# A change to a kernel

A Trainium2 kernel in raw Bass. Each change is traced through the code before it is run; then its result is given, and at the end why.

## The inputs

From the reference program:

~~~python
D_MODEL = 1024
BATCH = 1
SEQ = 256
DEPTH = 1
HEAD_DIM = 64
W_BR = D_MODEL // 2
N_BRANCH = 3
H_A = W_BR // HEAD_DIM
MOBA_BLOCK = 256
MOBA_TOPK = 3
MOBA_QCHUNK = 32
DIL_PAIRS = ((128, 1), (512, 4), (2048, 16))
N_DIL = len(DIL_PAIRS)
H_B = W_BR // HEAD_DIM
DIL_QCHUNK = 64
H_C = W_BR // HEAD_DIM
KV_C = 2
SWA_WINDOW = 128
N_BUCKETS = 32
REL_MAX_DIST = 2048
H_TOT = H_A + N_DIL * H_B + H_C
OFF_A = 0
OFF_B = H_A
OFF_C = H_A + N_DIL * H_B
EPS = 1e-6
NEG_INF = -1e30
SPLIT_SIZES = ([W_BR] * 4
               + [N_DIL * W_BR] * 3 + [W_BR]
               + [W_BR, KV_C * HEAD_DIM, KV_C * HEAD_DIM, W_BR]
               + [N_BRANCH * D_MODEL])
C_IN = int(sum(SPLIT_SIZES))
SPLIT_POINTS = [int(v) for v in np.cumsum(SPLIT_SIZES)[:-1]]
D_MIX = D_MODEL
ATTN_HEADS = (D_MIX // 2) // HEAD_DIM
ATTN_DIM = ATTN_HEADS * HEAD_DIM
CONV_DIM = D_MIX - ATTN_DIM
CONV_K = 3
IDX_HEADS = 8
IDX_DIM = 64
IDX_SCALE = (IDX_DIM ** -0.5) * (IDX_HEADS ** -0.5)
def setup_inputs(seed=0):
    out = dict(first_inputs(seed))
    for name, value in second_inputs(seed + 1).items():
        if name != "x":
            out[name + "_2"] = value
    return out
def setup_inputs(seed=0):
    import zlib
    import numpy as np
    out = dict(_drawn_inputs(seed))
    spreads = {}
    factors = {'ln_g': 3.984,
     'qk_g': 5.259,
     'sinks': 56.136,
     'norm1_g_2': 8.825,
     'q_norm_g_2': 64.0,
     'k_norm_g_2': 64.0,
     'kidx_norm_g_2': 48.888,
     'norm2_g_2': 8.0,
     'w_router_2': 3.931,
     'router_bias_2': 8.0,
     'w1_2': 3.971,
     'w3_2': 3.718,
     'w2_2': 3.7,
     'ws1_2': 3.541,
     'ws3_2': 3.36,
     'ws2_2': 3.353}
    for name, (base, spread) in spreads.items():
        noise = np.random.default_rng([zlib.crc32(name.encode()), seed]).standard_normal(out[name].shape)
        drawn = base * np.exp(spread * noise) if base else spread * noise
        out[name] = __import__('jax').numpy.asarray(drawn.astype(out[name].dtype))
    for name, factor in factors.items():
        out[name] = (out[name] * factor).astype(out[name].dtype)
    return out
~~~

## The kernel

This version passes the check below. Parts that the changes do not touch are left out, as marked.

~~~python
import math
import numpy as np
import concourse.bass as bass
from concourse import mybir
from contextlib import ExitStack
F32 = mybir.dt.float32
F32R = mybir.dt.float32r
I32 = mybir.dt.int32
ALU = mybir.AluOpType
ACT = mybir.ActivationFunctionType
AX = mybir.AxisListType
P = 128
TOK = 256
NT = TOK // P
DM = 1024
KT = DM // P
HD = 64
W_BR = 512
WK = W_BR // P
# ... lines 20 to 22 left out
N_EXP = 64
ED = 256
FT = ED // P
TOP_KEYS = 64
TOPK_STEPS = 1 + 2 * TOP_KEYS // 8 + 2
SCALE = HD ** -0.5
# ... lines 29 to 31 left out
NREL_PAD = 384
CH = 512
N_ADA = 6 * DM // CH
C_ID, C_CAUS, C_FREQ, C_TRI, C_IOTA, C_THR_ROW = 0, 128, 384, 392, 520, 648
C_COL, C_EXP, C_THR, C_N = 776, 777, 778, 779
# ... lines 37 to 71 left out
        for hf in range(2):
# ... lines 73 to 79 left out
    for it in steps:
        if it[0] in SPLIT_OF and (SPLIT_OF[it[0]], it[1]) not in jobs:
            jobs.append((SPLIT_OF[it[0]], it[1]))
    s = []
    for it in steps:
# ... lines 85 to 89 left out
        if it[0] not in SPLIT_OF and it[0] != "branch":
            continue
        nxt = None
        last_gate = it[0] == "proj" and CHUNKS[it[1]][0] == "gate" and CHUNKS[it[1]][3] % (2 * CH) == CH
        if (it[0] in SPLIT_OF and it[-1] == NT - 1 and not last_gate) or (it[0] == "branch" and it[2:] == (1, 1)):
# ... lines 95 to 170 left out
RING = 2
JOBS, JOB = [], {}
# ... lines 173 to 177 left out
for _at, _it in enumerate(SCHEDULE):
    _key = weights_used(_it)
    if _key:
# ... lines 181 to 185 left out
        LAST_AT[JOB[_key]] = _at
for _j in FIRST_AT:
    assert _j < RING or FIRST_AT[_j] > LAST_AT[_j - RING], (JOBS[_j], JOBS[_j - RING])
SPLITS = [k for k in JOBS if k[0] not in ("w_ada", "w_branch")]
for _key in (("shared_up",), ("shared_down",)):
    JOB[_key] = len(JOBS)
    JOBS.append(_key)
RING_OFFSET = (RING - 1 - JOB["shared_up",]) % RING
BANKED = [it for it in SCHEDULE if it[0] in SPLIT_OF or it[0] == "branch"]
RESULTS = [it[1:] if it[0] == "drain" else it for it in SCHEDULE if it[0] not in SPLIT_OF and it[0] != "branch"]
USE = {it: n for n, it in enumerate(BANKED)}
HEADS = [it[1] for it in SCHEDULE if it[0] == "score"]
UNITS = [(n, g) for n in HEADS for g in range(len(units_of(n)) if n < 24 else 1)]
UNIT = {ng: u for u, ng in enumerate(UNITS)}
# ... lines 200 to 222 left out
BODY = 4
UP, DOWN = 2 * KT * ED, FT * DM
N_SMALL = 15
N_LATE = 6
NV = 2 * N_EXP
MAX_WORK = N_EXP + TOK * 8 // (P + 1)
def build(nc, a, out):
    ctx = ExitStack()
    with ctx:
        def sb(name, shape, dt=F32, stack=ctx):
            return stack.enter_context(nc.sbuf_tensor(name, shape, dt))
        sems = {}
        def S(name):
            if name not in sems:
                sems[name] = ctx.enter_context(nc.semaphore(name))
            return sems[name]
# ... lines 239 to 245 stand in the diff
        ln_g = sb("ln_g_cols", [P, 3, KT])
        qk_g = sb("qk_g_cols", [P, 6])
        q_scale = sb("q_scale", [P, 3])
# ... lines 249 to 261 left out
        ring = sb("ring", [P, RING, 4096], F32, attention)
# ... lines 263 to 266 left out
        L = sb("logits", [P, 2, 3, 386], F32, attention)
# ... lines 268 to 272 left out
        first = ExitStack()
# ... lines 274 to 278 left out
        O = sb("O", [P, 2, NT, W_BR], F32, first)
# ... lines 280 to 286 left out
        operands = ExitStack()
        raw = sb("raw_weights", [P, 2, UP + DOWN], F32, operands)
        early = ExitStack()
        xT = sb("xT", [P, KT, TOK], F32, early)
# ... lines 291 to 307 stand in the diff
        x = sb("x", [P, NT, DM], F32, second)
        routing = ExitStack()
        w_router = sb("w_router", [P, KT, N_EXP], F32, routing)
        rbias = sb("router_bias", [P, N_EXP], F32, routing)
        rarg = sb("rarg", [P, 2, NT, N_EXP], F32, routing)
        rexp = sb("rexp", [P, 2, NT, N_EXP], F32, routing)
        sig = sb("sig", [P, NT, N_EXP], F32, routing)
# ... lines 315 to 321 stand in the diff
        place = sb("place", [NV, 1], F32, routing)
        order = sb("order", [NV, NV], F32, routing)
        top8 = sb("top8", [P, 2, 8], F32, routing)
# ... lines 325 to 333 left out
        R = sb("rows2", [P, NT, 26, HD], F32, mixer)
# ... lines 335 to 347 left out
        routing.close()
        moe = ExitStack()
# ... lines 350 to 357 stand in the diff
        moe.close()
        second.close()
        operands.close()
        raw_flat = raw[:, :, :].rearrange("p r n -> p (r n)")
        bank = [ctx.enter_context(nc.psum_tensor(f"bank{i}", [P, 512], F32)) for i in range(8)]
        proj_b, score_b, flip_b, value_b, turn_b = bank[0:2], bank[2:4], bank[4:6], bank[6], bank[7]
        wide_b = [turn_b, score_b[0]]
        acc_b, up_b, y_b = bank[0:4], bank[4:6], bank[6:8]
        hidden_b, turned_b = bank[4], bank[5]
        gather_b = [y_b[0], y_b[1], hidden_b, turned_b]
        block = ctx.enter_context(nc.Block())
        def view(j, kind):
            if kind == "down":
                return raw_flat[:, RING * 4096:RING * 4096 + DOWN].rearrange("p (f n) -> p f n", f=FT)
            slot = ring[:, (j + RING_OFFSET) % RING, :]
            if kind == "k8":
                return slot.rearrange("p (k n) -> p k n", k=KT)
            if kind == "k4":
                return slot.rearrange("p (k n) -> p k n", k=WK)
# ... lines 377 to 385 left out
        def raw_up(buf, kh, m):
            return buf[:, UP // 2 * m:UP // 2 * (m + 1)].rearrange("p (k n) -> p k n", k=KT)[:, 4 * kh:4 * kh + 4, :]
        def bank_taken(eng, n):
            eng.wait_ge(S(f"bank_free_{n % 2}"), n // 2 + 1)
        def job_ready(eng, j):
            eng.wait_ge(S(f"ring_loaded_{j % RING}"), 16 * (2 if JOBS[j][0] == "shared_up" else 1)
                        + 16 * sum(1 for i in range(j % RING, j, RING)))
        @block.sync
        def _(sp):
            d_rows = "(p k) n -> p k n"
            def load(j):
                kind, arg = JOBS[j][0], JOBS[j][1:]
                done = S(f"ring_loaded_{j % RING}")
                if j >= RING:
                    if kind == "shared_down":
                        sp.wait_ge(S("bank_full"), len(BANKED))
                    last = LAST_STEP.get(j - RING, ("none",))
                    if last[0] == "ada":
                        sp.wait_ge(S("ada_summed"), last[1] + 1)
                    elif last[0] == "branch":
                        sp.wait_ge(S("bank_full"), USE[last] + 1)
                    elif last[0] == "split":
                        sp.wait_ge(S("w_lo"), PIECES * (SPLITS.index(last[1:3]) + 1))
                if kind == "w_in":
                    _, c0, w, _ = CHUNKS[arg[0]]
                    src = a["w_in"][0].rearrange(d_rows, k=KT)[:, :, c0:c0 + w]
                    sp.dma_start(view(j, "kv" if w == 256 else "k8"), src).then_inc(done, 16)
                elif kind == "w_in_2":
                    _, c0, w, _ = CHUNKS2[arg[0]]
                    src = a["w_in_2"][0].rearrange(d_rows, k=KT)[:, :, c0:c0 + w]
                    sp.dma_start(view(j, "kiwi" if w == 72 else "k8"), src).then_inc(done, 16)
                elif kind == "w_ada":
                    src = a["w_ada_2"][0].rearrange(d_rows, k=KT)[:, :, CH * arg[0]:CH * arg[0] + CH]
                    sp.dma_start(view(j, "k8"), src).then_inc(done, 16)
                elif kind == "w_branch":
                    src = a["w_branch"][0, arg[0]].rearrange("(k p) n -> p k n", p=P)
                    sp.dma_start(view(j, "k4"), src).then_inc(done, 16)
                elif kind == "w_out":
                    src = a["w_out"][0].rearrange("(k p) n -> p k n", p=P)[:, :, CH * arg[0]:CH * arg[0] + CH]
                    sp.dma_start(view(j, "k8"), src).then_inc(done, 16)
                elif kind == "w_out_2":
                    src = a["w_out_2"][0].rearrange("(k p) n -> p k n", p=P)[:, :, CH * arg[0]:CH * arg[0] + CH]
# ... lines 428 to 435 left out
            for it in SCHEDULE:
# ... lines 437 to 443 left out
                if it[0] == "score" and it[1] < 24:
                    for g, (_, _, _, _, row) in enumerate(units_of(it[1])):
# ... lines 446 to 450 left out
                        if u >= BIAS_SLOTS:
                            sp.wait_ge(S("logits"), u - BIAS_SLOTS + 1)
                        src = bass.AP(rel_dram.tensor, row * NREL_PAD, [[1, P], [1, 2 * P]])
                        sp.dma_start(bias[:, u % BIAS_SLOTS, :], src).then_inc(S(f"bias_loaded_{u % BIAS_SLOTS}"), 16)
                if weights_used(it) == JOBS[at]:
                    load(at)
# ... lines 457 to 473 stand in the diff
                    sp.dma_start(raw[:, r % 2][:, UP // 2 * m:UP // 2 * (m + 1)].unsqueeze(1), src)\
# ... lines 475 to 480 stand in the diff
                with sp.If(n_work > r - 1):
                    if r >= 2:
                        sp.wait_ge(S("down_lo"), 2 * (r - 1))
                    load_entry(r, r)
            with sp.Fori(1, -(-(MAX_WORK + 1) // BODY)) as m:
                for r in range(BODY):
                    i = m * BODY + r
                    with sp.If(n_work > i - 1):
                        sp.wait_ge(S("down_lo"), 2 * i - 2)
# ... lines 490 to 495 left out
        def _(gp):
# ... lines 497 to 509 left out
            for it in RESULTS:
# ... lines 511 to 514 left out
                if it[0] == "start":
# ... lines 516 to 528 left out
                    for i, s in enumerate((2, 5)):
                        gp.dma_start(gate_bc[:, i, :], a["b_ada_2"][0:1, s * DM:(s + 1) * DM].to_broadcast([P, DM])).then_inc(small, 16)
                if it == ("norm", 0):
                    bank_taken(gp, USE["out1", 1, 1])
                    late = S("late_loaded")
                    gp.dma_start(pos_i[:, :], a["positions_2"][0].rearrange("(t p) -> p t", p=P)).then_inc(late, 16)
                    for j in range(3):
                        gp.dma_start(conv_w[:, j, :], a["conv_w_2"][0, j].rearrange("(k p) -> p k", p=P)).then_inc(late, 16)
                    gp.dma_start(w_router[:, :, :], a["w_router_2"][0].rearrange("(p k) n -> p k n", k=KT)).then_inc(late, 16)
                    gp.dma_start(rbias[:, :], a["router_bias_2"].to_broadcast([P, N_EXP])).then_inc(late, 16)
# ... lines 539 to 544 stand in the diff
                if nth >= 1:
                    act.wait_ge(S("x_rstd"), nth)
                    act.wait_ge(S("x_scaled"), nth)
                act.activation(spare[:, 0:DM], x[:, t, :], ACT.Square, accum_out=msum[:, 0:1]).then_inc(S("x_squared"), 1)
# ... lines 549 to 559 left out
            for it in RESULTS:
# ... lines 561 to 658 left out
                if it[0] == "turn2":
                    for g in range(4):
                        for t in range(NT):
                            act.wait_ge(S("turned"), TURN[it + (g, t)] + 1)
                            nb = 4 if g < 3 else 1
                            act.activation(T2[:, 4 * g:4 * g + nb, t * P:(t + 1) * P],
                                           turn_b[:, 0:P * nb].rearrange("p (b n) -> p b n", b=nb), ACT.Copy,
                                           scale=SCALE if g == 0 else 1.0).then_inc(S("turn_free"), 1)
# ... lines 667 to 686 left out
                if it[0] == "flip":
# ... lines 688 to 690 left out
                    for g in range(ng):
# ... lines 692 to 694 left out
                            act.wait_ge(S("value_product"), 2 * (i - 1))
                        act.activation(PT[:, i % 2, g, :], flip_b[u % 2][:, 0:384], ACT.Copy).then_inc(S("probsT"), 1)
# ... lines 697 to 717 stand in the diff
            act.wait_ge(S("up_loaded_0"), 32)
# ... lines 719 to 734 stand in the diff
                               .then_inc(S("down_hi"), 1)
                        nxt = (r + 1) % BODY
                        act.wait_ge(S(f"up_loaded_{nxt}"), 32 * (m4 + 1 + (r + 1) // BODY))
                        for m in range(2):
# ... lines 739 to 758 stand in the diff
            def x_scale(x, t):
                nonlocal n_scaled
# ... lines 761 to 763 left out
            def bc(ap2, n):
                return ap2.unsqueeze(2).to_broadcast([ap2.shape[0], ap2.shape[1], n])
            n_gt = 0
            for it in RESULTS:
                kind0 = it[0]
                if kind0 in ("start", "norm"):
# ... lines 770 to 777 left out
                    def rest_of_x(n):
                        t, q = n // 2, n % 2
                        dve.wait_ge(S("a_hi"), (0 if kind0 == "start" else 8) + n + 1)
                        sl = (slice(None), slice(4 * q, 4 * q + 4), slice(t * P, (t + 1) * P))
# ... lines 782 to 1060 left out
                    def chain(ins):
                        nonlocal k
                        ins.then_inc(step, 1)
                        k += 1
                        dve.wait_ge(step, k)
# ... lines 1066 to 1117 left out
                    def chain(ins):
                        nonlocal k
                        ins.then_inc(step, 1)
                        k += 1
                        dve.wait_ge(step, k)
# ... lines 1123 to 1137 left out
                if kind0 == "router":
                    step = S("router_step")
                    k = 0
                    def chain(ins):
                        nonlocal k
                        ins.then_inc(step, 1)
                        k += 1
                        dve.wait_ge(step, k)
# ... lines 1146 to 1165 left out
                    chain(dve.reciprocal(gsum[:, :], gsum[:, :]))
                    for j in range(2):
                        ins = dve.tensor_copy(taken[:, :, N_EXP * j:N_EXP * j + N_EXP], sel[:, :, :])
# ... lines 1169 to 1175 stand in the diff
                    dve.tensor_scalar(used[:, :], counted, consts[:, C_THR:C_THR + 1], None, ALU.is_gt)\
                       .then_inc(S("used_ready"), 1)
                    for t in range(NT):
# ... lines 1179 to 1186 left out
                    dve.tensor_scalar(order[:, :], consts[:, C_IOTA:C_IOTA + NV], place[:, 0:1],
                                      used[:, 0:1], ALU.is_equal, ALU.mult).then_inc(S("order_ready"), 1)
# ... lines 1189 to 1192 left out
                    dve.tensor_copy(prow[:, :], y_b[0][:, 0:TOK]).then_inc(S("rows_turned"), 1)
                    dve.wait_ge(S("list_product"), 1)
                    dve.tensor_copy(work[0:1, 1:1 + 2 * NV], y_b[1][0:1, 0:2 * NV]).then_inc(S("work_ready"), 1)
                    dve.tensor_copy(work[0:1, 0:1], y_b[1][0:1, 2 * NV:2 * NV + 1]).then_inc(S("work_ready"), 1)
            for f in range(FT):
# ... lines 1198 to 1226 stand in the diff
                for r in range(BODY):
                    i = m4 * BODY + r
                    with dve.If(n_work > i):
                        nxt = (r + 1) % BODY
                        for f in range(FT):
# ... lines 1232 to 1257 stand in the diff
                    tmp = qn[:, hf, :]
                    o = x[:, t, hf * CH:hf * CH + CH]
                    dve.tensor_tensor(tmp, acc_b[2 * t + hf][:, :], gate_bc[:, 1, hf * CH:hf * CH + CH], ALU.mult)\
                       .then_inc(S("final_step"), 1)
                    dve.wait_ge(S("final_step"), 2 * t + hf + 1)
                    dve.tensor_tensor(o, o, tmp, ALU.add).then_inc(S("out_ready"), 1)
        @block.tensor
        def _(pe):
            PASSES = ((0, 0), (0, 1), (1, 0))
# ... lines 1267 to 1471 left out
            def up(w1, w3, f):
                for m, w in enumerate((w1, w3)):
                    for k in range(KT):
                        mm = pe.matmul(up_b[f][:, m * TOK:(m + 1) * TOK], w[:, k, f:ED:FT], xT[:, k, :],
                                       start=(k == 0), stop=(k == KT - 1))
                mm.then_inc(S(f"shared_up_{f}"), 1)
            def down(w2, f, first_of_all):
                for t in range(NT):
                    for hf in range(2):
# ... lines 1481 to 1495 stand in the diff
            pe.matmul(y_b[0][:, 0:NV], tri, taken[:, 0, :], start=True, stop=True)
            pe.matmul(y_b[0][:, NV:2 * NV], ones[:, :], taken[:, 0, :], start=True, stop=False)
            pe.matmul(y_b[0][:, NV:2 * NV], tri, taken[:, 1, :], start=False, stop=True)
# ... lines 1499 to 1503 left out
            pe.matmul(y_b[1][:, 0:1], tri, used[:, :], start=True, stop=True).then_inc(S("places_counted"), 1)
# ... lines 1505 to 1508 left out
            pe.wait_ge(S("order_ready"), 1)
            pe.matmul(y_b[1][0:1, 0:NV], consts[:, C_EXP:C_EXP + 1], order[:, :], start=True, stop=True)
# ... lines 1511 to 1591 stand in the diff
    ratio = (np.log(np.maximum(dist, 1).astype(np.float32) / np.float32(16)) / np.float32(math.log(2048 / 16)))
    large = np.minimum(16 + (ratio * np.float32(16)).astype(np.int32), 31)
# ... lines 1594 to 1636 left out
~~~

## The check

Each version is built for the chip and then run in the instruction-level simulator with its race detector on. The run must end, and the outputs must be finite and agree with the reference within bounds. A version can fail by a data race, a semaphore race, a deadlock, NaN or inf, wrong values, a read of memory that it has not written, or a refusal by the build. The simulator fills memory that was never written with NaN and refuses most reads of bytes that still belong to an earlier tile.

## Change 1, to the kernel above

~~~diff
--- before.py
+++ after.py
@@ -239,7 +239,8 @@
         ctx.enter_context(nc.allow_non_contiguous_dma(reason="small vectors onto partitions"))
         rel_dram = nc.dram_tensor("rel_rows", (40, NREL_PAD), F32, kind="Internal").ap()
         place_rows = nc.dram_tensor("place_rows", (NV, TOK), F32, kind="Internal").ap()
-        place_cols = nc.dram_tensor("place_cols", (P, NV, 2 * NT), F32, kind="Internal").ap()
+        place_cols = nc.dram_tensor("place_cols", (P, NV, 3 * NT), F32, kind="Internal").ap()
+        h2_rows = nc.dram_tensor("h2_rows", (TOK, DM), F32, kind="Internal").ap()
         consts = sb("consts", [P, C_N])
         ident = consts[:, C_ID:C_ID + P]
         ones = sb("ones", [P, P])
@@ -291,17 +292,17 @@
         early.close()
         y_hi = sb("y_hi", [P, DM], F32R, operands)
         y_lo = sb("y_lo", [P, DM], F32R, operands)
-        x_hi = sb("x_hi", [P, NT, KT, P], F32R, operands)
-        x_lo = sb("x_lo", [P, NT, KT, P], F32R, operands)
+        h2 = sb("h2", [P, NT, DM], F32, operands)
+        xg = sb("x_gathered", [P, 2, DM], F32, operands)
         hs = sb("hs", [P, FT, TOK], F32, operands)
         hT = sb("hT", [P, FT, TOK], F32, operands)
         row4 = sb("block_rows", [P, BODY, TOK], F32, operands)
-        col4 = sb("block_cols", [P, BODY, 2 * NT], F32, operands)
+        col4 = sb("block_cols", [P, BODY, 3 * NT], F32, operands)
         down_lo = sb("down_lo", [P, FT, DM], F32R, operands)
         xe_hi = sb("x_block_hi", [P, KT, P], F32R, operands)
         xe_lo = sb("x_block_lo", [P, KT, P], F32R, operands)
-        pick = sb("pick", [P, 2, NT, P], F32R, operands)
-        put = sb("put", [P, 2, TOK], F32R, operands)
+        pick = sb("pick", [P, 2, NT, P], F32, operands)
+        put = sb("put", [P, TOK], F32R, operands)
         sb("operands_end", [P, 1152], F32, operands)
         second = ExitStack()
         work = sb("work", [1, 1 + 2 * NV], I32, second)
@@ -315,7 +316,7 @@
         sel = sb("sel", [P, NT, N_EXP], F32, routing)
         taken = sb("taken", [P, NT, NV], F32, routing)
         ranks = sb("ranks", [P, NT, NV], F32, routing)
-        pcol = sb("pcol", [P, NV, 2 * NT], F32, routing)
+        pcol = sb("pcol", [P, NV, 3 * NT], F32, routing)
         prow = sb("prow", [NV, TOK], F32, routing)
         gsum = sb("gsum", [P, NT], F32, routing)
         used = sb("used", [NV, 1], F32, routing)
@@ -350,8 +351,9 @@
         down_hi = sb("down_hi", [P, FT, DM], F32R, moe)
         h_hi = sb("h_hi", [P, FT, P], F32R, moe)
         h_lo = sb("h_lo", [P, FT, P], F32R, moe)
-        gcol = sb("block_gates", [P, 1], F32, moe)
-        sb("routing_end", [P, 224], F32, moe)
+        gcol = sb("block_gates", [P, BODY, 1], F32, moe)
+        tok = sb("block_tokens", [P, BODY, 1], I32, moe)
+        sb("routing_end", [P, 472], F32, moe)
         he = hT[:, 0, :]
         up_hi = sb("up_hi", [P, 2, KT, 2, ED], F32R, moe)
         up_lo = sb("up_lo", [P, 2, KT, 2, ED], F32R, moe)
@@ -457,17 +459,20 @@
                     at += 1
             for j in range(at, len(JOBS)):
                 load(j)
+            for t in range(NT):
+                sp.wait_ge(S("h2_copied"), 2 * t + 2)
+                sp.dma_start(h2_rows[t * P:(t + 1) * P, :], h2[:, t, :]).then_inc(S("h2_stored"), 16)
             sp.wait_ge(S("rows_turned"), 1)
             sp.dma_start(place_rows, prow[:, :]).then_inc(S("places_stored"), 16)
+            sp.wait_ge(S("token_columns"), NT)
             sp.dma_start(place_cols, pcol[:, :, :]).then_inc(S("places_stored"), 16)
             sp.wait_ge(S("places_stored"), 32)
             sp.wait_ge(S("work_ready"), 2)
             n_work = sp.value_load(work[0:1, 0:1], min_val=0, max_val=MAX_WORK)
+            def load_columns(i, r):
+                v = sp.value_load(work[0:1, bass.ds(i + 1 + NV, 1)], min_val=0, max_val=NV - 1)
+                sp.dma_start(col4[:, r, :].unsqueeze(1), place_cols[:, bass.ds(v, 1), :]).then_inc(S(f"columns_loaded_{r}"), 16)
             def load_entry(i, r):
-                v = sp.value_load(work[0:1, bass.ds(i + 1 + NV, 1)], min_val=0, max_val=NV - 1)
-                done = S(f"places_loaded_{r}")
-                sp.dma_start(col4[:, r, :].unsqueeze(1), place_cols[:, bass.ds(v, 1), :]).then_inc(done, 16)
-                sp.dma_start(row4[:, r, :], place_rows[bass.ds(v, 1), :].to_broadcast([P, TOK])).then_inc(done, 16)
                 e = sp.value_load(work[0:1, bass.ds(i + 1, 1)], min_val=0, max_val=N_EXP - 1)
                 for m, name in enumerate(("w1_2", "w3_2")):
                     src = a[name][0].rearrange("e (p k) n -> p e (k n)", k=KT)[:, bass.ds(e, 1), :]
@@ -475,6 +480,11 @@
                       .then_inc(S(f"up_loaded_{r}"), 16)
                 src = a["w2_2"][0].rearrange("e (p f) n -> p e (f n)", f=FT)[:, bass.ds(e, 1), :]
                 sp.dma_start(raw[:, r % 2][:, UP:].unsqueeze(1), src).then_inc(S(f"down_loaded_{r}"), 16)
+                v = sp.value_load(work[0:1, bass.ds(i + 1 + NV, 1)], min_val=0, max_val=NV - 1)
+                sp.dma_start(row4[:, r, :], place_rows[bass.ds(v, 1), :].to_broadcast([P, TOK])).then_inc(S(f"row_loaded_{r}"), 16)
+                load_columns(i + 2, (r + 2) % BODY)
+            for r in range(2):
+                load_columns(r, r)
             for r in range(BODY):
                 if r == 1:
                     sp.wait_ge(S("block_done"), 1)
@@ -539,6 +549,48 @@
                 if it in NTH_NORM:
                     kind = CHUNKS[it[1]][0] if it[0] == "proj" else CHUNKS2[it[1]][0]
                     inverse_root({"kv": 2, "kiwi": 1}.get(kind, 8), HD, "head_sums", NTH_NORM[it] + 1, "head_rstd")
+                if it[0] == "router":
+                    gp.wait_ge(S("consts_loaded"), 16)
+                    for t in range(NT):
+                        gp.tensor_scalar(pcol[:, :, NT + 2 * t + 1], consts[:, C_COL:C_COL + 1].to_broadcast([P, NV]),
+                                         float(t * P), None, ALU.add).then_inc(S("token_columns"), 1)
+            def make_pick(i, r, loads):
+                gp.wait_ge(S("consts_loaded"), 16)
+                gp.wait_ge(S(f"columns_loaded_{r}"), 16 * loads)
+                if not (isinstance(i, int) and i < 2):
+                    gp.wait_ge(S("tokens_product"), i - 1)
+                gp.sem_inc(S("picks_begun"), 1)
+                for t in range(NT):
+                    gp.tensor_scalar(pick[:, r % 2, t, :], consts[:, C_IOTA:C_IOTA + P], col4[:, r, t:t + 1], None, ALU.is_equal)\
+                      .then_inc(S("pick_ready"), 1)
+            def gather_rows(i, r):
+                gp.wait_ge(S("h2_stored"), 16 * NT)
+                gp.wait_ge(S("tokens_ready"), i + 1)
+                if not (isinstance(i, int) and i < 2):
+                    gp.wait_ge(S("rows_turned_in_1"), i - 1)
+                gp.sem_inc(S("gathers_begun"), 1)
+                gp.indirect_dma_start(out=xg[:, r % 2, :], out_offset=None, in_=h2_rows,
+                                      in_offset=bass.IndirectOffsetOnAxis(ap=tok[:, r, 0:1], axis=0))\
+                  .then_inc(S(f"rows_gathered_{r}"), 16)
+            for i in range(2):
+                make_pick(i, i, 1)
+            for i in range(2):
+                gather_rows(i, i)
+            gp.wait_ge(S("work_ready"), 2)
+            n_work = gp.value_load(work[0:1, 0:1], min_val=0, max_val=MAX_WORK)
+            with gp.Fori(0, -(-MAX_WORK // BODY)) as m4, gp.If(n_work > m4 * BODY):
+                for r in range(BODY):
+                    i = m4 * BODY + r
+                    with gp.If(n_work > i):
+                        after = (r + 2) % BODY
+                        make_pick(i + 2, after, m4 + 1 + (r + 2) // BODY)
+                        gp.wait_ge(S("consts_loaded"), 16)
+                        gp.wait_ge(S("block_done"), i + 1)
+                        gp.wait_ge(S(f"row_loaded_{r}"), 16 * (m4 + 1))
+                        gp.sem_inc(S("puts_begun"), 1)
+                        gp.tensor_scalar(put[:, :], row4[:, r, :], consts[:, C_COL:C_COL + 1], None, ALU.is_equal)\
+                          .then_inc(S("put_ready"), 1)
+                        gather_rows(i + 2, after)
         @block.scalar
         def _(act):
             def x_square(x, t, nth):
@@ -697,21 +749,18 @@
                 if it[0] == "router":
                     act.wait_ge(S("router_args"), 2)
                     act.activation(rexp[:, :, :, :], rarg[:, :, :, :], ACT.Exp).then_inc(S("router_exp"), 1)
+            for t in range(NT):
+                for q in range(2):
+                    act.wait_ge(S("h2_turned"), 2 * t + q + 1)
+                    act.activation(h2[:, t, q * CH:(q + 1) * CH], bank[2 * t + q][:, :], ACT.Copy).then_inc(S("h2_copied"), 1)
             for f in range(FT):
                 act.wait_ge(S(f"shared_up_{f}"), 1)
                 act.activation(hs[:, f, :], up_b[f][:, 0:TOK], ACT.Silu).then_inc(S(f"shared_silu_{f}"), 1)
-            for k in range(KT // 2):
-                for t in range(NT):
-                    n = 2 * k + t
-                    act.wait_ge(S("h2_turned"), n + 1)
-                    act.activation(x_hi[:, t, 2 * k:2 * k + 2, :],
-                                   y_b[t][:, 0:2 * P].rearrange("p (b n) -> p b n", b=2), ACT.Copy)\
-                       .then_inc(S("x_hi_ready"), 1)
-            def copy_block(nth, q, z):
-                act.wait_ge(S(f"gathered_{q}{z}"), nth)
-                act.activation((xe_hi, xe_lo)[z][:, 4 * q:4 * q + 4, :],
-                               gather_b[2 * q + z][:, :].rearrange("p (b n) -> p b n", b=4), ACT.Copy)\
-                   .then_inc(S(f"block_ready_{q}{z}"), 1)
+            def round_rows(i):
+                for q in range(2):
+                    act.wait_ge(S(f"rows_turned_in_{q}"), i + 1)
+                    act.activation(xe_hi[:, 4 * q:4 * q + 4, :], y_b[q][:, :].rearrange("p (b n) -> p b n", b=4), ACT.Copy)\
+                       .then_inc(S(f"x_hi_ready_{q}"), 1)
             def round_up_weights(r, kh, m):
                 act.activation(up_hi[:, r % 2, 4 * kh:4 * kh + 4, m, :], raw_up(raw[:, r % 2, :], kh, m), ACT.Copy)\
                    .then_inc(S("up_hi"), 1)
@@ -719,16 +768,13 @@
             for kh in range(2):
                 for m in range(2):
                     round_up_weights(0, kh, m)
-            for q in range(2):
-                for z in range(2):
-                    copy_block(1, q, z)
+            round_rows(0)
             act.wait_ge(S("work_ready"), 2)
             n_work = act.value_load(work[0:1, 0:1], min_val=0, max_val=MAX_WORK)
             with act.Fori(0, -(-MAX_WORK // BODY)) as m4, act.If(n_work > m4 * BODY):
                 for r in range(BODY):
                     i = m4 * BODY + r
                     with act.If(n_work > i):
-                        act.wait_ge(S("block_done"), i + 1)
                         act.wait_ge(S(f"down_loaded_{r}"), 16 * (m4 + 1))
                         for f in range(FT):
                             act.activation(down_hi[:, f, :], raw[:, r % 2][:, UP + f * DM:UP + (f + 1) * DM], ACT.Copy)\
@@ -739,20 +785,17 @@
                             round_up_weights(nxt, 0, m)
                         act.wait_ge(S("up_done"), i + 1)
                         act.activation(hs[:, 0, :], hidden_b[:, 0:ED], ACT.Silu).then_inc(S("silu_done"), 1)
-                        copy_block(i + 2, 0, 0)
-                        copy_block(i + 2, 0, 1)
+                        round_rows(i + 1)
                         act.wait_ge(S("h_turned"), i + 1)
                         act.activation(h_hi[:, :, :], turned_b[:, 0:ED].rearrange("p (f n) -> p f n", f=FT), ACT.Copy)\
                            .then_inc(S("h_hi_ready"), 1)
-                        copy_block(i + 2, 1, 0)
-                        round_up_weights(nxt, 1, 0)
-                        act.wait_ge(S("gates_ready"), i + 1)
+                        for m in range(2):
+                            round_up_weights(nxt, 1, m)
+                        act.wait_ge(S("block_done"), i + 1)
                         for hf in range(2):
                             act.wait_ge(S(f"down_{hf}"), i + 1)
-                            act.activation(y_hi[:, hf * CH:(hf + 1) * CH], y_b[hf][:, :], ACT.Copy, scale=gcol[:, 0:1])\
+                            act.activation(y_hi[:, hf * CH:(hf + 1) * CH], y_b[hf][:, :], ACT.Copy, scale=gcol[:, r, 0:1])\
                                .then_inc(S(f"y_hi_{hf}"), 1)
-                        copy_block(i + 2, 1, 1)
-                        round_up_weights(nxt, 1, 1)
         @block.vector
         def _(dve):
             n_scaled = 0
@@ -1169,7 +1212,7 @@
                         ins.then_inc(S("taken_ready"), 1)
                     for t in range(NT):
                         for j in range(2):
-                            chain(dve.tensor_scalar(pcol[:, N_EXP * j:N_EXP * j + N_EXP, NT + t], sig[:, t, :],
+                            chain(dve.tensor_scalar(pcol[:, N_EXP * j:N_EXP * j + N_EXP, NT + 2 * t], sig[:, t, :],
                                                     gsum[:, t:t + 1], ROUTED, ALU.mult, ALU.mult))
                     dve.wait_ge(S("ranked"), 1)
                     counted = y_b[0][:, 2 * NV:2 * NV + 1]
@@ -1198,29 +1241,27 @@
                 dve.wait_ge(S(f"shared_silu_{f}"), 1)
                 dve.tensor_tensor(hT[:, f, :], hs[:, f, :], up_b[f][:, TOK:2 * TOK], ALU.mult)\
                    .then_inc(S(f"shared_h_{f}"), 1)
-            for k in range(KT // 2):
-                for t in range(NT):
-                    n = 2 * k + t
-                    dve.wait_ge(S("x_hi_ready"), n + 1)
-                    sl = x_hi[:, t, 2 * k:2 * k + 2, :]
-                    dve.tensor_tensor(x_lo[:, t, 2 * k:2 * k + 2, :],
-                                      y_b[t][:, 0:2 * P].rearrange("p (b n) -> p b n", b=2), sl.bitcast(F32),
-                                      ALU.subtract).then_inc(S("x_lo_ready"), 1)
-            def make_picks(r, loads):
-                dve.wait_ge(S(f"places_loaded_{r}"), loads)
-                dve.tensor_tensor(pick[:, r % 2], consts[:, C_IOTA:C_IOTA + P].unsqueeze(1).to_broadcast([P, NT, P]),
-                                  bc(col4[:, r, 0:NT], P), ALU.is_equal).then_inc(S("pick_ready"), 1)
-                dve.tensor_scalar(put[:, r % 2, :], row4[:, r, :], consts[:, C_COL:C_COL + 1], None, ALU.is_equal)\
-                   .then_inc(S("put_ready"), 1)
+            def take_tokens(i, r):
+                dve.wait_ge(S("tokens_product"), i + 1)
+                dve.tensor_copy(gcol[:, r, :], hidden_b[:, 0:1]).then_inc(S("gates_ready"), 1)
+                dve.tensor_copy(tok[:, r, :], hidden_b[:, 1:2]).then_inc(S("tokens_ready"), 1)
+            def rest_of_rows(i):
+                for q in range(2):
+                    dve.wait_ge(S(f"x_hi_ready_{q}"), i + 1)
+                    sl = slice(4 * q, 4 * q + 4)
+                    dve.tensor_tensor(xe_lo[:, sl, :], y_b[q][:, :].rearrange("p (b n) -> p b n", b=4),
+                                      xe_hi[:, sl, :].bitcast(F32), ALU.subtract).then_inc(S(f"x_lo_ready_{q}"), 1)
             def rest_of_up_weights(i, r, kh, m):
                 dve.wait_ge(S("up_hi"), 4 * i + 2 * kh + m + 1)
                 dve.tensor_tensor(up_lo[:, r % 2, 4 * kh:4 * kh + 4, m, :], raw_up(raw[:, r % 2, :], kh, m),
                                   up_hi[:, r % 2, 4 * kh:4 * kh + 4, m, :].bitcast(F32), ALU.subtract)\
                    .then_inc(S("up_lo"), 1)
-            make_picks(0, 32)
+            for i in range(2):
+                take_tokens(i, i)
             for kh in range(2):
                 for m in range(2):
                     rest_of_up_weights(0, 0, kh, m)
+            rest_of_rows(0)
             dve.wait_ge(S("work_ready"), 2)
             n_work = dve.value_load(work[0:1, 0:1], min_val=0, max_val=MAX_WORK)
             with dve.Fori(0, -(-MAX_WORK // BODY)) as m4, dve.If(n_work > m4 * BODY):
@@ -1232,26 +1273,23 @@
                             dve.wait_ge(S("down_hi"), 2 * i + f + 1)
                             dve.tensor_tensor(down_lo[:, f, :], raw[:, r % 2][:, UP + f * DM:UP + (f + 1) * DM],
                                               down_hi[:, f, :].bitcast(F32), ALU.subtract).then_inc(S("down_lo"), 1)
-                        dve.wait_ge(S("block_done"), i + 1)
-                        make_picks(nxt, 32 * (m4 + 1 + (r + 1) // BODY))
                         for m in range(2):
                             rest_of_up_weights(i + 1, nxt, 0, m)
-                        dve.wait_ge(S("gates_gathered"), i + 1)
-                        dve.tensor_copy(gcol[:, :], turned_b[:, ED:ED + 1]).then_inc(S("gates_ready"), 1)
                         dve.wait_ge(S("silu_done"), i + 1)
                         dve.tensor_tensor(he, hs[:, 0, :], hidden_b[:, ED:2 * ED], ALU.mult).then_inc(S("h_done"), 1)
+                        rest_of_rows(i + 1)
                         dve.wait_ge(S("h_hi_ready"), i + 1)
                         dve.tensor_tensor(h_lo[:, :, :], turned_b[:, 0:ED].rearrange("p (f n) -> p f n", f=FT),
                                           h_hi[:, :, :].bitcast(F32), ALU.subtract).then_inc(S("h_lo_ready"), 1)
-                        rest_of_up_weights(i + 1, nxt, 1, 0)
-                        dve.wait_ge(S("gates_ready"), i + 1)
+                        take_tokens(i + 2, (r + 2) % BODY)
+                        for m in range(2):
+                            rest_of_up_weights(i + 1, nxt, 1, m)
                         for hf in range(2):
                             dve.wait_ge(S(f"y_hi_{hf}"), i + 1)
                             c = slice(hf * CH, (hf + 1) * CH)
-                            dve.scalar_tensor_tensor(out=y_lo[:, c], in0=y_b[hf][:, :], scalar=gcol[:, 0:1],
+                            dve.scalar_tensor_tensor(out=y_lo[:, c], in0=y_b[hf][:, :], scalar=gcol[:, r, 0:1],
                                                      in1=y_hi[:, c].bitcast(F32), op0=ALU.mult, op1=ALU.subtract)\
                                .then_inc(S(f"y_lo_{hf}"), 1)
-                        rest_of_up_weights(i + 1, nxt, 1, 1)
             dve.wait_ge(S("experts_summed"), 1)
             for t in range(NT):
                 for hf in range(2):
@@ -1481,15 +1519,17 @@
                         mm = pe.matmul(acc_b[2 * t + hf][:, :], hT[:, f, t * P:(t + 1) * P], w2[:, f, hf * CH:hf * CH + CH],
                                        start=first_of_all, stop=False, skip_group_check=True)
                 return mm
+            for t in range(NT):
+                for q in range(2):
+                    for b in range(4):
+                        k = 4 * q + b
+                        mm = pe.transpose(bank[2 * t + q][:, b * P:(b + 1) * P], xT[:, k, t * P:(t + 1) * P], ident)
+                    mm.then_inc(S("h2_turned"), 1)
             j = JOB["shared_up",]
             job_ready(pe, j)
             pe.wait_ge(S("probsT"), len(UNITS))
             wv = view(j, "up")
-            for f in range(FT):
-                up(wv[:, 0], wv[:, 1], f)
-            for n in (1, 2):
-                bank_taken(pe, len(BANKED) - n)
-            pe.wait_ge(S("logits"), len(UNITS))
+            up(wv[:, 0], wv[:, 1], 0)
             pe.wait_ge(S("taken_ready"), 2)
             pe.wait_ge(S("valued"), 64)
             tri = consts[:, C_TRI:C_TRI + P]
@@ -1511,81 +1551,89 @@
             pe.matmul(y_b[1][0:1, NV:2 * NV], consts[:, C_COL:C_COL + 1], order[:, :], start=True, stop=True)
             pe.matmul(y_b[1][0:1, 2 * NV:2 * NV + 1], used[:, :], ones[:, 0:1], start=True, stop=True)\
               .then_inc(S("list_product"), 1)
-            pe.wait_ge(S("work_ready"), 2)
-            for k in range(KT // 2):
-                for t in range(NT):
-                    if k >= 1:
-                        pe.wait_ge(S("x_lo_ready"), 2 * (k - 1) + t + 1)
-                    for b in range(2):
-                        mm = pe.transpose(y_b[t][:, b * P:(b + 1) * P], xT[:, 2 * k + b, t * P:(t + 1) * P], ident)
-                    mm.then_inc(S("h2_turned"), 1)
+            up(wv[:, 0], wv[:, 1], 1)
             j = JOB["shared_down",]
             job_ready(pe, j)
+            pe.wait_ge(S("h2_copied"), 2 * NT)
             for f in range(FT):
                 pe.wait_ge(S(f"shared_h_{f}"), 1)
                 mm = down(view(j, "down"), f, f == 0)
             mm.then_inc(S("block_done"), 1)
-            def gather(r, q, z):
-                for b in range(4):
-                    for t in range(NT):
-                        mm = pe.matmul(gather_b[2 * q + z][:, b * P:(b + 1) * P], (x_hi, x_lo)[z][:, t, 4 * q + b, :],
-                                       pick[:, r % 2, t, :], start=(t == 0), stop=(t == 1))
-                mm.then_inc(S(f"gathered_{q}{z}"), 1)
+            def find_tokens(i, r):
+                pe.wait_ge(S("pick_ready"), NT * i + NT)
+                for t in range(NT):
+                    mm = pe.matmul(hidden_b[:, 0:2], pick[:, r % 2, t, :], col4[:, r, NT + 2 * t:NT + 2 * t + 2],
+                                   start=(t == 0), stop=(t == 1))
+                mm.then_inc(S("tokens_product"), 1)
+            def turn_rows(r, loads):
+                pe.wait_ge(S(f"rows_gathered_{r}"), 16 * loads)
+                for q in range(2):
+                    for b in range(4):
+                        k = 4 * q + b
+                        mm = pe.transpose(y_b[q][:, b * P:(b + 1) * P], xg[:, r % 2, k * P:(k + 1) * P], ident)
+                    mm.then_inc(S(f"rows_turned_in_{q}"), 1)
+            def scatter(hf, n):
+                pe.wait_ge(S(f"y_lo_{hf}"), n)
+                for t in range(NT):
+                    for part in (y_hi, y_lo):
+                        mm = pe.matmul(acc_b[2 * t + hf][:, :], put[:, t * P:(t + 1) * P],
+                                       part[:, hf * CH:hf * CH + CH], start=False, stop=False, skip_group_check=True)
+                return mm
             DOWN_PASSES = [(f, 0, z) for f in range(FT) for z in range(2)] + [(f, 1, 0) for f in range(FT)]
-            pe.wait_ge(S("x_lo_ready"), KT)
-            pe.wait_ge(S("pick_ready"), 1)
-            for q in range(2):
-                for z in range(2):
-                    gather(0, q, z)
+            def expert_block(i, r, nxt_loads):
+                nxt = (r + 1) % BODY
+                pe.wait_ge(S("tokens_ready"), i + 2)
+                for k in range(KT):
+                    if k % 4 == 0:
+                        pe.wait_ge(S(f"x_lo_ready_{k // 4}"), i + 1)
+                        pe.wait_ge(S("up_lo"), 4 * i + k // 2 + 2)
+                    for n, (zx, zw) in enumerate(PASSES):
+                        mm = pe.matmul(hidden_b[:, :], (xe_hi, xe_lo)[zx][:, k, :],
+                                       (up_hi, up_lo)[zw][:, r % 2, k].rearrange("p m n -> p (m n)"),
+                                       start=(k == 0 and n == 0), stop=(k == KT - 1 and n == 2))
+                mm.then_inc(S("up_done"), 1)
+                first = isinstance(i, int)
+                if not first:
+                    for hf in range(2):
+                        pe.wait_ge(S(f"y_lo_{hf}"), i)
+                turn_rows(nxt, nxt_loads)
+                if not first:
+                    pe.wait_ge(S("put_ready"), i)
+                    scatter(0, i)
+                pe.wait_ge(S("h_done"), i + 1)
+                for f in range(FT):
+                    mm = pe.transpose(turned_b[:, f * P:(f + 1) * P], he[:, f:ED:FT], ident)
+                mm.then_inc(S("h_turned"), 1)
+                if not first:
+                    scatter(1, i).then_inc(S("block_done"), 1)
+                find_tokens(i + 2, (r + 2) % BODY)
+                pe.wait_ge(S("h_hi_ready"), i + 1)
+                pe.wait_ge(S("down_lo"), 2 * i + 2)
+                for hf in range(2):
+                    pe.wait_ge(S(f"x_lo_ready_{hf}"), i + 2)
+                    for n, (f, zh, zw) in enumerate(DOWN_PASSES):
+                        if hf == 0 and n == 2 * FT:
+                            pe.wait_ge(S("h_lo_ready"), i + 1)
+                        mm = pe.matmul(y_b[hf][:, :], (h_hi, h_lo)[zh][:, f, :],
+                                       (down_hi, down_lo)[zw][:, f, hf * CH:hf * CH + CH],
+                                       start=(n == 0), stop=(n == len(DOWN_PASSES) - 1))
+                    mm.then_inc(S(f"down_{hf}"), 1)
+            for i in range(2):
+                if i:
+                    pe.wait_ge(S("tokens_ready"), i)
+                find_tokens(i, i)
+            turn_rows(0, 1)
             n_work = pe.value_load(work[0:1, 0:1], min_val=0, max_val=MAX_WORK)
-            with pe.Fori(0, -(-MAX_WORK // BODY)) as m4, pe.If(n_work > m4 * BODY):
-                for r in range(BODY):
-                    i = m4 * BODY + r
-                    nxt = (r + 1) % BODY
+            expert_block(0, 0, 1)
+            with pe.Fori(0, -(-(MAX_WORK - 1) // BODY)) as m4, pe.If(n_work > m4 * BODY + 1):
+                for b in range(BODY):
+                    i = m4 * BODY + (b + 1)
                     with pe.If(n_work > i):
-                        pe.wait_ge(S("block_ready_11"), i + 1)
-                        for t in range(NT):
-                            mm = pe.matmul(turned_b[:, ED:ED + 1], pick[:, r % 2, t, :].bitcast(F32),
-                                           col4[:, r, NT + t:NT + t + 1], start=(t == 0), stop=(t == 1))
-                        mm.then_inc(S("gates_gathered"), 1)
-                        for k in range(KT):
-                            if k % 4 == 0:
-                                pe.wait_ge(S("up_lo"), 4 * i + k // 2 + 2)
-                            for n, (zx, zw) in enumerate(PASSES):
-                                mm = pe.matmul(hidden_b[:, :], (xe_hi, xe_lo)[zx][:, k, :],
-                                               (up_hi, up_lo)[zw][:, r % 2, k].rearrange("p m n -> p (m n)"),
-                                               start=(k == 0 and n == 0), stop=(k == KT - 1 and n == 2))
-                        mm.then_inc(S("up_done"), 1)
-                        pe.wait_ge(S("pick_ready"), i + 2)
-                        gather(nxt, 0, 0)
-                        gather(nxt, 0, 1)
-                        pe.wait_ge(S("h_done"), i + 1)
-                        pe.wait_ge(S("gates_ready"), i + 1)
-                        for f in range(FT):
-                            mm = pe.transpose(turned_b[:, f * P:(f + 1) * P], he[:, f:ED:FT], ident)
-                        mm.then_inc(S("h_turned"), 1)
-                        gather(nxt, 1, 0)
-                        pe.wait_ge(S("h_hi_ready"), i + 1)
-                        pe.wait_ge(S("down_lo"), 2 * i + 2)
-                        for hf in range(2):
-                            pe.wait_ge(S(f"block_ready_0{hf}"), i + 2)
-                            for n, (f, zh, zw) in enumerate(DOWN_PASSES):
-                                if hf == 0 and n == 2 * FT:
-                                    pe.wait_ge(S("h_lo_ready"), i + 1)
-                                mm = pe.matmul(y_b[hf][:, :], (h_hi, h_lo)[zh][:, f, :],
-                                               (down_hi, down_lo)[zw][:, f, hf * CH:hf * CH + CH],
-                                               start=(n == 0), stop=(n == len(DOWN_PASSES) - 1))
-                            mm.then_inc(S(f"down_{hf}"), 1)
-                        gather(nxt, 1, 1)
-                        pe.wait_ge(S("put_ready"), i + 1)
-                        for hf in range(2):
-                            pe.wait_ge(S(f"y_lo_{hf}"), i + 1)
-                            for t in range(NT):
-                                for part in (y_hi, y_lo):
-                                    mm = pe.matmul(acc_b[2 * t + hf][:, :], put[:, r % 2, t * P:(t + 1) * P],
-                                                   part[:, hf * CH:hf * CH + CH], start=False, stop=False,
-                                                   skip_group_check=True)
-                        mm.then_inc(S("block_done"), 1)
+                        expert_block(i, (b + 1) % BODY, m4 + 1 + (b + 2) // BODY)
+            pe.wait_ge(S("put_ready"), n_work)
+            for hf in range(2):
+                mm = scatter(hf, n_work)
+            mm.then_inc(S("block_done"), 1)
             pe.matmul(y_b[0][0:1, 0:1], ones[:, 0:1], ones[:, 0:1], start=True, stop=True).then_inc(S("experts_summed"), 1)
 def rel_bucket(dist):
     dist = np.maximum(dist, 0)
~~~

### Trace

1. Hunks in order.
 - DRAM: `place_cols` grows to 3*NT columns; `h2_rows` is new.
 - Operands stack: `h2` and `xg` replace `x_hi` and `x_lo`; `col4` grows; `pick` becomes F32; `put` is single.
 - Routing stack: `pcol` grows. Moe stack: `gcol` and `tok` are per slot, `routing_end` goes from 224 to 472.
 - sync: stores h2, waits for `token_columns`, and splits column loads from row loads.
 - gpsimd: token columns, picks, puts and row gathers.
 - scalar: copies h2 and rounds gathered rows; the `block_done` wait moves down.
 - vector: `take_tokens` and `rest_of_rows` replace the picks.
 - tensor: h2 transposes into banks 0 to 3; the `bank_taken`, `logits` and `work_ready` waits go; shared `up` for f=1 moves behind the list product; `scatter` runs one block late.

2. Layout. h2 and xg take 2048 floats each, as x_hi and x_lo did. col4 adds 8 and put gives back 256, so `second` starts 248 floats lower. pcol adds 256, so routing ends 8 higher. `routing_end` adds 248, and with `tok` the start of `up_hi` moves with it if small tensors are padded to 8 floats. Whether `operands_end` has 248 floats to spare depends on omitted lines.

3. Columns. Can `col4` slot 0 be overwritten early? `load_entry(2, 2)` loads entry 4 there after `down_lo` >= 2. DVE increments that after `take_tokens(0, 0)`, which waited for `tokens_product` >= 1, and the product had waited for the picks. The reuse is ordered. Counts: entry 4 is picked in block 2 with loads = 0+1+4//4 = 2, so `columns_loaded_0` >= 32, the second load. A middle trip, i=5, r=1, m4=1, picks entry 7 in slot 3 at 16*2: entries 3 and 7. The last trip, i=n_work-1, needs columns n_work+1, and `load_entry(n_work-1)` supplies them. With MAX_WORK=79 the highest column index stays near 210 of 257.

4. Picks and tokens. `make_pick(i+2)` waits for `tokens_product` >= i+1, which frees slot i%2. `find_tokens(i+2)` overwrites bank 4 after `h_done` >= i+1, and silu has read the bank by then. Block i+1 waits for `tokens_ready` >= i+3 before its up product. The start also holds: find_tokens(1) waits for `tokens_ready` >= 1. The pick sum gives a gate and a token from 0 to 255, and an empty slot gives gate 0 and token 0, a legal row. GpSimd reads only SBUF here.

5. Gathers. xg slot i%2 is rewritten after `rows_turned_in_1` >= i+1. `h2_stored` >= 32 is the full count of both stores, and the stores wait for `h2_copied` 2 and 4. The row index always lies within 256.

6. Could the delayed scatter deadlock? In block i, PE turns rows i+1, gathered by gp in block i-1, then waits for `put_ready` >= i, also from gp block i-1. It finishes scatter(i-1), so `block_done` reaches i+1. Meanwhile gp has made pick i+2 before waiting for that value. Then find_tokens runs, DVE takes tokens and gp gathers. The final scatter needs `put_ready` >= n_work, which gp block n_work-1 gives. No cycle is found. The single `put` is rewritten only after the prior scatter.

7. Removed ACT wait. `down_hi` in block 0 overlays routing buffers, including part of pcol. ACT waits for `down_loaded_0`, and sync issued that load after `places_stored` >= 32 and `work_ready` >= 2. In later blocks `down_{hf}` was awaited before the rewrite. `y_hi` over the closed xT space still waits for `block_done` >= 1.

8. Removed PE waits. Banks 0 to 3 are now written right after the router products. The drains of the out products feed x, its norm and xT, which those products need, but the router's own logits bank is in omitted lines. Nothing printed shows a conflict.

9. Moved shared up. The old order was `up(..., 0)`, `up(..., 1)`, ranks, places, `list_product`. The new order ends with `list_product` and then `up(wv[:, 0], wv[:, 1], 1)`. Who may overwrite the shared_up weights? `view` puts them in ring slot `(j + RING_OFFSET) % RING`. With RING=2 and RING_OFFSET=(1-J)%2, that is slot 1, floats 4096 to 8191 of ring. `raw` has 6144 floats per buffer. The "down" view at `raw_flat[:, RING * 4096:...]`, placed just beyond the ring, shows that raw lies over ring. The closing line that makes this so is omitted, but the arithmetic and the offset point to it.

10. `load_entry(0, 0)` writes w1 and w3 into floats 0 to 4095, slot 0. Then `raw[:, r % 2][:, UP:]` receives w2 in floats 4096 to 6143. Those are the first 2048 floats of slot 1, the half for one of the shared up matrices, still read by `w[:, k, f:ED:FT]` for f=1.

11. Does a wait order them? Sync waits for `h2_copied` (before the first up), `rows_turned`, `token_columns` (gp), `places_stored`, and `work_ready` >= 2. DVE gives `work_ready` after `list_product`, which PE now signals before up f=1. Formerly the same chain came after both ups, and TensorE's matmuls complete in program order, so it covered them. `load_entry(0, 0)` has no further wait; `block_done` >= 1 is asked only at r == 1. `shared_up_1` reaches ACT but never sync. The w2 DMA is therefore unordered against up f=1's reads. By the Trainium skill's architecture page, engines synchronize only through semaphores, so program position gives no help.

12. Weighing. The other handoffs close, apart from the layout slack left open. The DMA may in fact arrive after the short up product, leaving correct values, but the detector needs only the missing order. The forecast is a data race between the first w2 load and the shared up product on ring slot 1.

Verdict before the run: it fails with a data race (chance of passing: 9 in 100).

### Result

The version failed with a data race.

~~~text
RaceCondition: Single-core race (core 0)
WRITE(raw_weights) without proper synchronization with prior op READ(ring) which is PE instruction #2599, but this WRITE is only synchronized with PE instructions through #2598. The current op is SDMA packets on HWDGE queue of SP (qSPDynamicHW) engines 0,1,2,3,4,5,6,7,8,9,10,11,12,13,14,15 (#106 on engine 0).
Prior Instruction I-7473 :  PE Matmult out=[dt.float32@bank5_set:[[512, 128], [1, 256]]] in=[dt.float32@xT_set:[[2048, 128], [1, 256]], dt.float32@ring_set+4097:[[8192, 128], [2, 128]]] start_tensor_calc=True stop_tensor_calc=False tile_size=(128, 128) tile_position=(0, 0) 
Current Instruction I-302 :  SP DMACopy out=[dt.float32@raw_weights_set+4096:[[12288, 128], [1, 2048]], R64[SP_bcreg0_lo:SP_bcreg0_hi]] in=[dt.float32@in_w2_2_dram_set:R[SP_tmp_298][[2048, 128], [1, 2048]], R64[SP_bcreg0_lo:SP_bcreg0_hi]] queue=qSPDynamicHW mode=Copy oob_is_err=True cce_op=AluOpType.bypass single_packet=False ant_dge_precooked=True  update:S[down_loaded_0]+=16
~~~

## Trying a fix

Steps 9 to 11 found this. PE instruction #2599, reading `ring` at +4097 into `bank5`, is `up(wv[:, 0], wv[:, 1], 1)`; the SP write at `raw_weights` +4096, updating `down_loaded_0`, is entry 0's w2 load. SP must wait for `shared_up_1` before `load_entry(0, 0)`.

~~~diff
--- before.py
+++ after.py
@@ -486,4 +486,5 @@
             for r in range(2):
                 load_columns(r, r)
+            sp.wait_ge(S("shared_up_1"), 1)
             for r in range(BODY):
                 if r == 1:
~~~

The last matmul of the moved product gives `shared_up_1`, and TensorE matmuls complete in program order, so the wait covers every read of slot 1. PE needs no entry load before that signal, hence no cycle. Entry 1 still waits for `block_done`. The semaphore gets one increment and ACT's wait is unchanged. The remaining risk is a later fault in the block loop or the layout that this early race hid; the recounted handoffs close. Chance of passing: 85 in 100.

The patched version passed the check.

The pass confirms the cause and shows no second fault on this input; the patched version was not run on a chip. The patch cures the race but adds more order than needed. The wait also holds back entry 0's w1 and w3 loads, which fill floats 0 to 4095, outside slot 1, and its row load. Their overlap with the moved product is given up. A wait just before the w2 load would keep it for w1 and w3, but not for the row load, which `load_entry` issues after w2.

## Why change 1 failed

A DMA may overwrite bytes that another engine reads only after a signal given behind the last of those reads. The rule is in the code and in the race report; the Trainium skill's architecture page adds that engines synchronize only through semaphores. Before the change, both `up` calls preceded `list_product` in PE order, so the `work_ready` gate covered them.

A chip run could read expert weights in place of shared ones. How often the DMA would arrive in time is not run.

The trace in hindsight. The forecast was right, and by the reported cause. Steps 9 to 11 decided it, and their slot, float range and `block_done` gate hold when recounted. Step 9 inferred from the printed down view that raw lies over ring; the message confirms it, since the two tensors' offsets meet in the same bytes. The slack in step 2 and the router bank in step 8 rested on omitted lines. The patched version differs from the failing one by a single wait and leaves both untouched, so its pass shows that neither causes a failure in this check.

To carry over. When a product is moved behind a signal that another engine's chain leads back to a DMA, list every buffer that DMA overwrites, those under another tensor's name included, and check that the moved reads still precede the signal or have one of their own.
